# A change to a kernel

A Trainium2 kernel in raw Bass. Each change is traced through the code before it is run; then its result is given, and at the end why.

## The inputs

From the reference program:

~~~python
D_MODEL = 1024
BATCH = 1
SEQ = 512
DEPTH = 2
DEC_BATCH = 8
DEC_SEQ = 1
PAST_LEN = 512
PAGE_SIZE = 128
N_A_LAYERS = DEPTH // 2
N_B_LAYERS = DEPTH - N_A_LAYERS
CHUNK = 128
D_GM = 3 * D_MODEL
N_SGU_GROUPS = 8
SGU_GROUP = D_GM // N_SGU_GROUPS
N_HEADS = 8
HEAD_DIM = D_MODEL // (2 * N_HEADS)
V_DIM = 2 * HEAD_DIM
Q_BLOCK = 128
N_EXPERT_GROUPS = 4
EXPERTS_PER_GROUP = 4
N_EXPERTS = N_EXPERT_GROUPS * EXPERTS_PER_GROUP
TOP_K_INNER = 2
D_EXPERT = 256
RMS_EPS = 1e-6
MASK_VALUE = -1e30
kernel_name = 'yoco_gmlp_diffattn_hmoe_step'
F32 = jnp.float32
~~~

The reference program's inputs, by name, type and shape:

~~~text
x_prompt: float32 [1, 512, 1024]
x_sample: float32 [8, 1, 1024]
cache_k: float32 [40, 128, 8, 2, 64]
cache_v: float32 [40, 128, 8, 128]
page_table: int32 [8, 4]
norm_mix: float32 [2, 1024]
norm_ffn: float32 [2, 1024]
w_uv: float32 [1, 1024, 6144]
sgu_gain: float32 [1, 3072]
w_sgu: float32 [1, 8, 128, 128]
b_sgu: float32 [1, 8, 128]
w_gmlp_o: float32 [1, 3072, 1024]
norm_kv: float32 [1024]
w_k: float32 [1024, 1024]
w_v: float32 [1024, 1024]
w_q: float32 [1, 1024, 1024]
lam_q: float32 [1, 2, 64]
lam_k: float32 [1, 2, 64]
subln_gain: float32 [1, 128]
w_attn_o: float32 [1, 1024, 1024]
w_router_group: float32 [2, 1024, 4]
b_router_group: float32 [2, 4]
w_router_expert: float32 [2, 4, 1024, 4]
b_router_expert: float32 [2, 4, 4]
w_e_gate: float32 [2, 16, 1024, 256]
w_e_up: float32 [2, 16, 1024, 256]
w_e_down: float32 [2, 16, 256, 1024]
norm_final: float32 [1024]
~~~

## The kernel

This version passes the check below. Parts that the changes do not touch are left out, as marked.

~~~python
import math
from contextlib import ExitStack
import concourse.bass as bass
from concourse import mybir
F32 = mybir.dt.float32
F32R = mybir.dt.float32r
I32 = mybir.dt.int32
ALU = mybir.AluOpType
ACT = mybir.ActivationFunctionType
AX_X = mybir.AxisListType.X
P = 128
D = 1024
DC = D // P
SEQ = 512
NB = 8
T = SEQ + NB
HALF = T // 2
NT = SEQ // P
DG = 3 * D
GC = DG // P
# ... lines 21 to 25 left out
NEG = 4
TOPK = 2
DE = 256
EPS = 1e-6
PAGES = 4
# ... lines 31 to 34 left out
SLOTS = 128
# ... lines 36 to 44 left out
AO0 = VP0 + NB * PAGES // 2
MOE1 = AO0 + 4
END = MOE1 + 3 * NE
UVC, GOC, KVQC, AOC = 0, 2 * GC, 2 * GC + 3 * DC, 2 * GC + 6 * DC
# ... lines 49 to 56 left out
EARLY = 24
# ... lines 58 to 64 stand in the diff
    p = np.arange(P)[:, None]
# ... lines 66 to 112 left out
def vector_tiles(n):
    return () if n in (2, 4) else (1, 3)
def scalar_tiles(n):
    return [t for t in range(5) if t not in vector_tiles(n)]
# ... lines 117 to 119 left out
    return sum(loads_per_block(c) for c in range(b % RING, b + 1, RING))
def done(chunk):
    return chunk + 2
def plain(ap):
    return ap.bitcast(F32)
def build(nc, a, out):
    ctx = ExitStack()
    placed = {}
    def sb(name, shape, dt=F32):
        placed[name] = -(-nc.sbuf_base // 32) * 32
        return ctx.enter_context(nc.sbuf_tensor(name, shape, dt))
    def parts_in(name, shape):
        return nc.alloc_sbuf_tensor_at(name + "_parts", shape, F32R, offset=placed[name])
    def sem(name):
        return ctx.enter_context(nc.semaphore(name))
    def sems(stage, names):
        return [sem(f"{stage}_{n}") for n in names.split()]
    with ctx:
        x = sb("x", [P, 5, D])
        hT = sb("hT", [P, DC, T])
        ring = sb("ring", [P, RING, SLOTW])
        U = sb("U", [P, GC * T])
        V = sb("V", [P, GC * T])
# ... lines 143 to 146 left out
        ident, ones = c_["ident"], c_["ones"]
        gains = sb("gains", [P, 5, DC])
        sgain = sb("sgain", [P, GC])
# ... lines 150 to 155 stand in the diff
        pt = sb("pt", [1, NB * PAGES], I32)
        ss = sb("ss", [P, 5])
        rstd = sb("rstd", [P, 5])
        root = sb("root", [P, 40])
        vtmp = sb("vtmp", [P, 2, T])
        x_parts = parts_in("x", [P, 5 * D])
        hT_parts = parts_in("hT", [P, DC, T])
# ... lines 163 to 165 left out
        ps = ctx.enter_context(nc.psum_tensor("ps", [P, 8, 512], F32))
        def take(region, at, shape):
            n = math.prod(shape)
            ap = region[:, at:at + n]
            if len(shape) == 2:
                ap = ap.rearrange("p (a b) -> p a b", a=shape[0])
            if len(shape) == 3:
                ap = ap.rearrange("p (a b c) -> p a b c", a=shape[0], b=shape[1])
            return ap
        hTflat = hT[:, :, :].rearrange("p j t -> p (j t)")
        xflat = x[:, :, :].rearrange("p t f -> p (t f)")
        hh = take(x_parts, 0, (DC, T))
        sqs = take(xflat, DC * T, (NT, P))
        v8sq, v8n, v8g = (xflat[:, DC * T + k * GC * NB:DC * T + (k + 1) * GC * NB] for k in range(3))
        bsg = take(vtmp[:, :, :].rearrange("p a t -> p (a t)"), 0, (NG, P))
# ... lines 181 to 187 stand in the diff
        hid = take(U, e1 + 4 * SLOTS, (2, 2, SLOTS))
# ... lines 189 to 194 stand in the diff
        tok8 = take(U, 5 * D + DC * T, (3, D))[0:NB]
        assert 5 * D + DC * T + 3 * D <= GC * T
        otok = take(U, NT * D, (NT, D))
# ... lines 198 to 239 left out
        oh = take(V_parts, 0, (DC, T))
# ... lines 241 to 259 left out
        for name, shape in (("l", (5, 20)), ("eg", (5, NEG)), ("cand", (5, NEG)), ("oh", (5, NEG)),
# ... lines 261 to 266 left out
            R[name] = take(V, r0, shape)
            r0 += math.prod(shape)
        assert r0 <= NT * DG
# ... lines 270 to 277 stand in the diff
        h_dram = nc.dram_tensor("h_dram", [T, D], F32, kind="Internal").ap()
        pairs_dram = nc.dram_tensor("pairs_dram", [TOPK * T, D], F32, kind="Internal").ap()
        q_dram = nc.dram_tensor("q_dram", [NB, D], F32, kind="Internal").ap()
        own_dram = nc.dram_tensor("own_dram", [NB, 2 * NH], F32, kind="Internal").ap()
        loaded = [sem(f"loaded{s}") for s in range(RING)]
        ld_x = [sem(f"ld_x{t}") for t in range(5)]
        again_x = sem("again_x")
        ld_c, ld_w, ld_pt, ld_bs = sem("ld_c"), sem("ld_w"), sem("ld_pt"), sem("ld_bs")
        (prep_init, prep_tp, prep_v, prep_lam, prep_lame) = sems(
            "prep", "init tp v lam lame")
        chain = sem("chain")
        (norm_sq_a, norm_sq_v, norm_var, norm_root, norm_rs, norm_xn, norm_tp, norm_ev) = sems(
            "norm", "sq_a sq_v var root rs xn tp ev")
        mm = sem("mm")
        split_hi, split_lo = sem("split_hi"), sem("split_lo")
        norm_hi, norm_lo, u_hi, u_lo = sem("norm_hi"), sem("norm_lo"), sem("u_hi"), sem("u_lo")
        ld_past = sem("ld_past")
        rows_out = sem("rows_out")
        att_lo = sem("att_lo")
        (uv_gelu, uv_tp, uv_ev, uv_sq) = sems(
# ... lines 298 to 305 stand in the diff
            "moe", "lg rt ex mk cum idx put at tab who xs0 hi lo xh xl ht he ld0 ld1 tp tev gu silu hid dn ya yv st0 st1 gat0 gat1 gat2 "
            "gat3 gat4 comb over")
        gathered = [moe_gat0, moe_gat1, moe_gat2, moe_gat3, moe_gat4]
        ovfs = [{k: sem(f"ovf{n}_{k}") for k in "ld pe dve act st".split()} for n in range(2)]
        (kvq_cp, kvq_tp, kvq_ev, kvq_kst0, kvq_kst1, kvq_vst, kvq_qst, kvq_qld0, kvq_qld1) = sems(
            "kvq", "cp tp ev kst0 kst1 vst qst qld0 qld1")
        (att_bias, att_qk, att_neg, att_ex, att_a, att_tp, att_aT, att_pv, att_o, att_var,
         att_root, att_on, att_tp2, att_ev) = sems(
            "att", "bias qk neg ex a tp aT pv o var root on tp2 ev")
        (dec_prod, dec_red, dec_own, dec_ownr, dec_tp, dec_max0, dec_max, dec_ex, dec_c, dec_aTp, dec_aT, dec_pv,
         dec_o, dec_otp, dec_sq, dec_root, dec_o2, dec_otp2, dec_ev, dec_vown, dec_diag, dec_dt) = sems(
# ... lines 317 to 320 left out
        def link(eng, ins):
            ins.then_inc(chain, 1)
            chained[0] += 1
            eng.wait_ge(chain, chained[0])
# ... lines 325 to 328 left out
        def low_parts(b, half):
            return take(ring_parts[:, b % RING, :], 0, (DC, 256))[:, :, half * P:(half + 1) * P]
        def rows_of(t):
            return P if t < NT else NB
        def cols_of(t):
            return slice(t * P, t * P + rows_of(t))
# ... lines 335 to 355 left out
        def _(sp):
# ... lines 357 to 398 left out
            def experts(base, layer, behind):
# ... lines 400 to 409 left out
                load(base + 4, wd[0], (2, D))
# ... lines 411 to 417 stand in the diff
                with sp.Fori(0, 6) as i:
# ... lines 419 to 462 left out
            for t in range(5):
                dst = out["y_prompt"][0, t * P:(t + 1) * P, :] if t < NT else out["y_sample"][:, 0, :]
                sp.wait_ge(fin_y, t + 1)
                sp.dma_start(dst, xn[0:rows_of(t), t].rearrange("p c f -> p (c f)")).then_inc(fin_st, 16)
# ... lines 467 to 472 stand in the diff
                .then_inc(ld_bs, 16)
# ... lines 474 to 478 left out
            g.wait_ge(mm, done(GOC - 1))
            g.wait_ge(gate_vt, 2)
            for t in range(5):
                src = a["x_prompt"][0, t * P:(t + 1) * P, :] if t < NT else a["x_sample"][:, 0, :]
                g.dma_start(x[0:rows_of(t), t, :], src).then_inc(again_x, 16)
            g.wait_ge(gate_v8, 2)
# ... lines 485 to 491 stand in the diff
                g.wait_ge(moe_who, layer + 1)
                def gather(k):
# ... lines 494 to 500 stand in the diff
                    g.wait_ge(moe_ya, before + k + 1)
                    g.wait_ge(moe_yv, before + k + 1)
                    g.indirect_dma_start(
                        pairs_dram, bass.IndirectOffsetOnAxis(ap=idx_i[0:SLOTS, NE + k:NE + k + 1], axis=0),
                        ye[0:SLOTS, k % 2, :], None,
                        bounds_check=TOPK * T - 1, oob_is_err=False).then_inc((moe_st0, moe_st1)[k % 2], 16)
# ... lines 507 to 557 left out
        def _(s):
            s.dma_start(K[:, :], a["geometry"]).then_inc(ld_c, 16)
            mats = [(gains[:, 0:2, :], a["norm_mix"].rearrange("l (p c) -> p l c", c=DC)),
                    (gains[:, 2:4, :], a["norm_ffn"].rearrange("l (p c) -> p l c", c=DC)),
# ... lines 562 to 570 stand in the diff
                    (w00[:, 1, :], a["b_sgu"][0, :, 0:1].rearrange("g o -> o g").broadcast_to([P, NG])),
# ... lines 572 to 574 left out
            for dst, src in mats:
                s.dma_start(dst, src, allow_slow_non_contiguous=True).then_inc(ld_w, 16)
            assert len(mats) == N_SMALL
            s.dma_start(pt[:, :], a["page_table"].rearrange("(o b) p -> o (b p)", o=1)).then_inc(ld_pt, 16)
            def high(chunk, b, half, i=0, per=0, gain=None):
                slot_loaded(s, b, i)
                if not (isinstance(i, int) and chunk < 2):
                    s.wait_ge(mm, i * per + done(chunk - 2))
# ... lines 583 to 586 left out
                for c in range(DC):
                    ins = s.activation(wh[:, chunk % 2, c, :], w[:, c, :], ACT.Copy,
                                       scale=gains[:, gain, c:c + 1])
                ins.then_inc(split_hi, 1)
            def norm_high(n, evs, to):
                for t in range(5):
                    s.wait_ge(norm_ev, evs + min(2 * t + 2, 9))
                    s.activation(to[:, :, cols_of(t)], hT[:, :, cols_of(t)], ACT.Copy).then_inc(norm_hi, 1)
            def norm_a(n, ready, normed=True):
                for t in scalar_tiles(n):
                    ready(s, t)
                    r = rows_of(t)
                    s.activation(xn[0:r, t].rearrange("p c f -> p (c f)"), x[0:r, t, :], ACT.Square,
                                 accum_out=ss[0:r, t:t + 1]).then_inc(norm_sq_a, 1)
                s.wait_ge(norm_var, n + 1)
                s.activation(root[:, 0:5], ss[:, :], ACT.Sqrt).then_inc(norm_root, 1)
                if normed:
                    s.wait_ge(norm_rs, n + 1)
                    for t in range(5):
                        r = rows_of(t)
                        s.activation(xn[0:r, t], x[0:r, t, :].rearrange("p (f c) -> p c f", c=DC), ACT.Copy,
                                     scale=rstd[0:r, t:t + 1]).then_inc(norm_xn, 1)
# ... lines 609 to 641 left out
            for c in range(GC):
# ... lines 643 to 648 left out
                if c == 0:
                    s.wait_ge(gate_var, 1)
                    s.activation(gss[:, 1], gss[:, 0], ACT.Sqrt).then_inc(gate_root, 1)
# ... lines 652 to 659 left out
            def copy_out(chunk, n, before):
                s.wait_ge(mm, done(chunk))
                if before + n >= 2:
# ... lines 663 to 673 stand in the diff
                s.activation(R["eg"], R["eg"], ACT.Exp).then_inc(moe_ex, 1)
# ... lines 675 to 732 left out
                with s.If(n_ovf > 0):
# ... lines 734 to 737 left out
                    for t in range(5):
                        s.dma_start(xn[0:rows_of(t), t].rearrange("p c f -> p (c f)"),
                                    h_dram[t * P:t * P + rows_of(t), :]).then_inc(o["ld"], 16)
                    with s.Fori(0, OVF) as t:
# ... lines 742 to 749 left out
                        s.wait_ge(o["pe"], t * 5 + 5)
# ... lines 751 to 760 stand in the diff
            for n in range(3 * DC):
# ... lines 762 to 769 left out
                s.wait_ge(mm, done(KVQC + n))
# ... lines 771 to 792 left out
            for k in range(steps + 2):
# ... lines 794 to 809 left out
                if k >= 2:
# ... lines 811 to 813 left out
                    s.activation(otok[:, q, h * P:(h + 1) * P], ps[:, 6 + n % 2, 0:P], ACT.Copy,
                                 scale=rz[:, n % 4, 0:1])
                    if n >= 1:
                        s.wait_ge(att_o, n)
                    s.activation(osq, ps[:, 6 + n % 2, 0:P], ACT.Square, scale=rz[:, n % 4, 0:1],
                                 accum_out=oss[:, q, h:h + 1]).then_inc(att_o, 1)
# ... lines 820 to 834 left out
            for t in range(NT):
                for half in range(2):
                    s.wait_ge(att_tp2, 2 * t + half + 1)
                    s.activation(oh[:, 4 * half:4 * half + 4, t * P:(t + 1) * P],
                                 ps[:, (2 * t + half) % 4, :].rearrange("p (c f) -> p c f", c=4), ACT.Copy,
                                 scale=subg[:, 0:1]).then_inc(att_ev, 1)
                if t == 0:
                    s.wait_ge(dec_sq, 1)
                    s.activation(dsm[0:64, 9:10], dsm[0:64, 8:9], ACT.Sqrt).then_inc(dec_root, 1)
            s.wait_ge(dec_otp2, 1)
            s.activation(oh[:, :, SEQ:T], ps[:, 7, 0:NB * NH].rearrange("p (b h) -> p h b", b=NB), ACT.Copy,
                         scale=subg[:, 0:1]).then_inc(dec_ev, 1)
            high(AOC, AO0, 0)
# ... lines 848 to 856 stand in the diff
        def _(pe):
            def product(chunk, pair, w, rhs_h, rhs_l, i=0, first=True, last=True):
                pe.wait_ge(split_lo, i * 12 + (chunk + 1))
                for c in range(DC):
                    for half in range(2):
                        to = ps[:, 2 * pair + half, 0:HALF]
                        x_h = rhs_h(c, half)
                        pe.matmul(to, wh[:, chunk % 2, c, :], x_h, start=first and c == 0, stop=False)
                        pe.matmul(to, w[:, c, :], x_h, start=False, stop=False)
                        ins = pe.matmul(to, wh[:, chunk % 2, c, :], rhs_l(c, half),
                                        start=False, stop=last and c == DC - 1)
                ins.then_inc(mm, 1)
            def of(t):
                return lambda c, half: t[:, c, half * HALF:(half + 1) * HALF]
            def turn(src, bank, sbank, prompt=True):
                if prompt:
# ... lines 873 to 889 stand in the diff
                        for c in range(DC):
                            ins = pe.transpose(ps[:, 4, c * NB:(c + 1) * NB], xn[0:r, t, c, :], ident[0:r, 0:r])
                        ins.then_inc(norm_tp, 1)
                        continue
                    for half in range(2):
                        if t >= 2:
                            pe.wait_ge(norm_ev, evs + 2 * (t - 2) + half + 1)
                        for c in range(4):
# ... lines 898 to 906 stand in the diff
            for g in range(NG):
                ins = pe.transpose(ps[:, 5 + g // 4, (g % 4) * P:(g % 4 + 1) * P], w_st[:, g, :], ident)
            ins = pe.transpose(ps[:, 7, 0:GC], sg_st, ident[0:GC, 0:GC])
            ins.then_inc(prep_tp, 1)
            pe.wait_ge(norm_lo, 5)
            pe.sem_inc(mm, 1)
# ... lines 913 to 935 left out
            for c in range(GC):
                pe.wait_ge(uv_gelu, GC + c)
                product(GC + c, c % 2, low_parts(UV0 + (GC + c) // 2, c % 2), of(hh), of(hT_parts))
                if c == 0:
                    pe.wait_ge(gate_v8, 1)
                    pe.matmul(ps[:, 5, 0:GC * NB], ones, v8sq, start=True, stop=True).then_inc(gate_vt, 1)
                if c >= 2:
                    spatial(c - 2)
            spatial(GC - 2)
# ... lines 945 to 953 stand in the diff
                for k in range(GC):
                    ins = pe.transpose(ps[0:NB, 2 + k // 4, (k % 4) * P:(k % 4 + 1) * P], v8n[:, k * NB:(k + 1) * NB],
                                       ident)
                ins.then_inc(gate_vt, 1)
            for n in range(DC):
                if n >= 2:
                    pe.wait_ge(back_cp, n - 1)
                if n == 1:
                    pe.wait_ge(gate_v8, 2)
                for kb in range(3):
                    if n == 0:
                        pe.wait_ge(u_lo, 8 * kb + 8)
                    product(GOC + 3 * n + kb, n % 2, low_parts(GO0 + n // 2 * 3 + kb, n % 2),
                            lambda c, half: uh[:, 8 * kb + c, half * HALF:(half + 1) * HALF],
                            lambda c, half: ul[:, 8 * kb + c, half * HALF:(half + 1) * HALF],
# ... lines 969 to 977 stand in the diff
                counts = ps[:, 6, 0:6 * NE]
# ... lines 979 to 988 left out
                def turn_rows(i, k):
                    pe.wait_ge((moe_ld0, moe_ld1)[k % 2], i * 16 + (8 * before + k // 2 * 16 + 16))
                    if not (isinstance(i, int) and k == 0):
# ... lines 992 to 998 stand in the diff
# ... lines 999 to 1055 left out
                with pe.If(n_ovf > 0):
                    with pe.Fori(0, OVF) as t:
# ... lines 1058 to 1064 left out
                        pe.wait_ge(o["dve"], t * 7 + 3)
# ... lines 1066 to 1078 stand in the diff
                            w = ow[:, f // 2, :].rearrange("p (c n) -> p c n", c=DC)
# ... lines 1080 to 1086 left out
                        for half in range(2):
                            for f in range(2):
# ... lines 1089 to 1098 stand in the diff
                pe.wait_ge(kvq_cp, n + 1)
# ... lines 1100 to 1102 left out
                turn(src, 4 + n % 2, 6 + n % 2, kind > 0).then_inc(kvq_tp, 1)
# ... lines 1104 to 1113 left out
            for k in range(steps + 3):
# ... lines 1115 to 1154 left out
                if k in DEC_STEPS:
                    n = DEC_STEPS.index(k)
                    pair, c = divmod(n, PAGES)
# ... lines 1158 to 1186 left out
            pe.transpose(ps[:, 7, 0:64], do64, ident[0:64, 0:64]).then_inc(dec_otp2, 1)
            pe.wait_ge(att_lo, 2 * NT + 1)
            for n in range(DC):
                if n >= 2:
                    pe.wait_ge(back_cp, DC + n - 1)
# ... lines 1192 to 1200 stand in the diff
            def norm_v(n, ready, gain, into, normed=True):
                for t in vector_tiles(n):
# ... lines 1203 to 1220 stand in the diff
                        for g_row, dst in zip(gain, into):
                            if t < NT:
                                src = ps[:, 2 * (t % 2) + half, :].rearrange("p (c f) -> p c f", c=4)
                                to = dst[:, 4 * half:4 * half + 4, t * P:(t + 1) * P]
                                gb = gains[:, g_row or 0, 4 * half:4 * half + 4].unsqueeze(2)\
                                    .broadcast_to([P, 4, P])
                            else:
                                src = ps[:, 4, 0:DC * NB].rearrange("p (c f) -> p c f", c=DC)
                                to = dst[:, :, SEQ:T]
                                gb = gains[:, g_row or 0, :].unsqueeze(2).broadcast_to([P, DC, NB])
                            if g_row is None:
                                e.tensor_copy(to, src).then_inc(norm_ev, 1)
                            else:
                                e.tensor_tensor(to, src, gb, ALU.mult).then_inc(norm_ev, 1)
# ... lines 1235 to 1252 left out
            norm_v(0, lambda q, t: q.wait_ge(ld_x[t], 16), [0], [hT])
# ... lines 1254 to 1257 left out
            for half in range(2):
                e.tensor_tensor(wT[:, 4 * half:4 * half + 4, :],
# ... lines 1260 to 1270 stand in the diff
            e.wait_ge(prep_lame, 1)
# ... lines 1272 to 1274 left out
            e.sem_inc(uv_ev, 1)
# ... lines 1276 to 1310 left out
            def gate(j):
# ... lines 1312 to 1316 left out
                to = ps[:, 4 + j % 4, :]
# ... lines 1318 to 1321 left out
                e.tensor_tensor(u[:, j, 0:SEQ], to, u[:, j, 0:SEQ], ALU.mult).then_inc(gate_uv, 1)
# ... lines 1323 to 1325 left out
            for c in range(GC):
                n = GC + c + 1
                low(n, UV0 + n // 2, n % 2)
                if c == 0:
# ... lines 1330 to 1335 stand in the diff
                    gated_low(c - 5)
# ... lines 1337 to 1343 left out
            e.wait_ge(gate_vt, 2)
# ... lines 1345 to 1363 stand in the diff
                o, before = ovfs[layer], layer * NE
                grow = 2 + layer
                L, oh, cand = R["l"], R["oh"], R["cand"]
# ... lines 1367 to 1373 left out
                iota = c_["iota"].unsqueeze(1).broadcast_to([P, 5, NEG])
                iota99 = c_["iota99"].unsqueeze(1).broadcast_to([P, 5, NEG])
# ... lines 1376 to 1385 stand in the diff
                link(e, e.tensor_tensor(
                    R["pick"].rearrange("p t (k g) -> p t k g", g=NEG),
# ... lines 1388 to 1400 left out
                    link(e, e.tensor_scalar(R["mm"][:, j, NT, :], R["mm"][:, j, NT, :], c_["valid"], None, ALU.mult))
                link(e, e.tensor_tensor(R["m"][:, 0:5], R["mm"][:, 0], R["mm"][:, 1], ALU.add))
                for t in range(5):
                    ins = e.tensor_tensor(R["before"][:, t + 1], R["before"][:, t], R["m"][:, t], ALU.add)
# ... lines 1405 to 1408 left out
                    e.tensor_tensor(of_slot[:, j, :, 0], R["mm"][:, j],
                                    c_["token"].unsqueeze(2).broadcast_to([P, 5, NE]), ALU.mult)
                    e.tensor_tensor(of_slot[:, j, :, 1], R["mm"][:, j],
                                    c_["place"][:, 5 * j:5 * j + 5].unsqueeze(2).broadcast_to([P, 5, NE]), ALU.mult)
                e.wait_ge(moe_cum, layer + 1)
                cnt, pos = R["cp"][:, 5], R["cp"][:, 0:5]
                link(e, e.tensor_copy(R["cp"], ps[:, 6, 0:6 * NE].rearrange("p (t k) -> p t k", t=6)))
# ... lines 1416 to 1498 left out
                    link(e, e.tensor_tensor(R["mm"][:, j], R["mm"][:, j], R["ge"], ALU.mult))
                    link(e, e.tensor_reduce(slot_f[:, :, j], R["mm"][:, j], AX_X, ALU.add))
# ... lines 1501 to 1516 left out
                link(e, e.tensor_reduce(R["of"][:, 1:1 + OVF], R["oe"], AX_X, ALU.add))
                link(e, e.tensor_reduce(R["of"][:, 0:1], R["ov"][0:1], AX_X, ALU.add))
                e.tensor_copy(ovf_i[:, :], R["of"])
# ... lines 1520 to 1526 left out
                with e.If(n_ovf > 0):
                    with e.Fori(0, OVF) as t:
# ... lines 1529 to 1534 left out
                        e.tensor_scalar(ov_place[:, :], ps[:, 3, 0:1], float(NOBODY), None, ALU.add).then_inc(o["dve"], 1)
# ... lines 1536 to 1542 stand in the diff
                                        ps[:, 0:2, 0:4 * SLOTS].rearrange("p h (c s) -> p h c s", c=4), gainx,
# ... lines 1544 to 1550 left out
                for t in range(5):
                    r = rows_of(t)
                    e.wait_ge(gathered[t], 16 * (layer + 1))
                    link(e, e.scalar_tensor_tensor(x[0:r, t, :], yg[0:r, t, 0, :], pair_w[0:r, t, 0:1], x[0:r, t, :],
# ... lines 1555 to 1561 stand in the diff
            low(KVQC, KVQ0, 0, gain=1)
# ... lines 1563 to 1656 left out
            for t in range(NT):
# ... lines 1658 to 1666 left out
                e.tensor_scalar(dsm[0:64, 8:9], dsm[0:64, 7:8], 1.0 / P, EPS, ALU.mult, ALU.add).then_inc(dec_sq, 1)
# ... lines 1668 to 1670 left out
            for t in range(NT):
                for half in range(2):
                    e.wait_ge(att_ev, 2 * t + half + 1)
                    at = (slice(None), slice(4 * half, 4 * half + 4), slice(t * P, (t + 1) * P))
                    e.scalar_tensor_tensor(hT_parts[at],
                                           ps[:, (2 * t + half) % 4, :].rearrange("p (c f) -> p c f", c=4),
                                           subg[:, 0:1], plain(oh[at]), ALU.mult, ALU.subtract).then_inc(att_lo, 1)
# ... lines 1678 to 1683 stand in the diff
                    low(AOC + n + 1, AO0 + (n + 1) // 2, (n + 1) % 2)
# ... lines 1685 to 1692 stand in the diff
            e.wait_ge(ld_bs, 32)
            for t in range(5):
                r = rows_of(t)
                e.scalar_tensor_tensor(xn[0:r, t].rearrange("p c f -> p (c f)"), x[0:r, t, :],
                                       rstd[0:r, t:t + 1], gfin[0:r, :], ALU.mult, ALU.mult).then_inc(fin_y, 1)
# ... lines 1698 to 1717 left out
~~~

## The check

Each version is built for the chip and then run in the instruction-level simulator with its race detector on. The run must end, and the outputs must be finite and agree with the reference within bounds. A version can fail by a data race, a semaphore race, a deadlock, NaN or inf, wrong values, a read of memory that it has not written, or a refusal by the build. The simulator fills memory that was never written with NaN and refuses most reads of bytes that still belong to an earlier tile.

## Change 1, to the kernel above

~~~diff
--- before.py
+++ after.py
@@ -58,7 +58,8 @@
 DEC_TURN = NB * PAGES - EARLY + 1
 DEC_JOIN = NH * NT - 2 * NB - 1
 DEC_STEPS = [DEC_JOIN + 1 + n for n in range(2 * NB)]
-N_SMALL = 15
+N_SMALL = 12
+N_ROUTER = 11
 def geometry():
     import numpy as np
     k = np.zeros((P, NCONST), np.float32)
@@ -150,6 +151,7 @@
         wT = sb("wT", [P, NG, P])
         wr = sb("wr", [P, 2, DC, 20])
         rbias = sb("rbias", [P, 2, 20])
+        wgain = sb("wgain", [P, 2, DC])
         w00 = sb("w00", [P, 2, NG])
         subg = sb("subg", [P, 1])
         neglam = sb("neglam", [P, 1])
@@ -181,7 +183,9 @@
         u = take(U, 0, (GC, T))
         xn = take(U, 0, (5, DC, P))
         e0 = 5 * D
-        xs = take(U, e0, (2, DC, P))
+        xnat = take(U, 0, (5, D))
+        xs = take(U, e0, (2, D))
+        xs_turned = xs.rearrange("p k (f c) -> p k c f", c=DC)
         xsT = take(U, e0 + 2 * D, (2, DC, SLOTS))
         e1 = e0 + 2 * D + 2 * DC * SLOTS
         sg = take(U, e1, (2, 2, SLOTS))
@@ -189,6 +193,11 @@
         sgt = take(U, e1, (2, DE))
         ye = take(U, e1 + 8 * SLOTS, (2, D))
         assert e1 + 8 * SLOTS + 2 * D <= GC * T
+        xT_go = take(hTflat, DG, (2, T))
+        xT_ao = take(U, e1 + 8 * SLOTS, (2, T))
+        sq_go = take(wT[:, :, :].rearrange("p g t -> p (g t)"), 0, (DC, P))
+        sq_ao = take(U, e1 + 8 * SLOTS + 2 * T + 5 * DC, (DC, P))
+        ss8s = (take(hTflat, DG + 2 * T, (5, DC)), take(U, e1 + 8 * SLOTS + 2 * T, (5, DC)))
         vtok = take(U, 0, (NT, D))
         ktok = take(U, NT * D, (2, 512))
         kvqh = take(U_parts, 5 * D, (DC, T))
@@ -270,8 +279,6 @@
         for name in ("oend", "oe", "oe2", "of"):
             R[name] = R[name][0:1]
         w_st = take(V, D, (NG, P))
-        wre_st = V[:, 2 * D:2 * D + 256].rearrange("p (l g f) -> p l g f", l=2, g=NEG)
-        wrg_st = V[:, 2 * D + 256:2 * D + 320].rearrange("p (l f) -> p l f", l=2)
         sg_st = V[0:GC, 2 * D + 320:2 * D + 448]
         lam_st = take(V, 2 * D + 448, (2, 2 * HD))
         lam_s = V[:, 2 * D + 704:2 * D + 712]
@@ -298,8 +305,9 @@
             "uv", "gelu tp ev sq")
         (gate_var, gate_root, gate_rs, gate_vn, gate_vs, gate_sp, gate_uv, gate_vt, gate_v8, gate_out) = sems(
             "gate", "var root rs vn vs sp uv vt v8 out")
-        (back_cp, back_tp, back_add) = sems(
-            "back", "cp tp add")
+        (back_cp, back_tp, back_add, back_xt, back_xe, back_sq) = sems(
+            "back", "cp tp add xt xe sq")
+        ld_r, prep_r = sem("ld_r"), sem("prep_r")
         (moe_lg, moe_rt, moe_ex, moe_mk, moe_cum, moe_idx, moe_put, moe_at, moe_tab, moe_who, moe_xs0, moe_hi, moe_lo, moe_xh, moe_xl, moe_ht, moe_he, moe_ld0, moe_ld1, moe_tp, moe_tev, moe_gu,
          moe_silu, moe_hid, moe_dn, moe_ya, moe_yv, moe_st0, moe_st1, moe_gat0, moe_gat1, moe_gat2, moe_gat3,
          moe_gat4, moe_comb, moe_over) = sems(
@@ -411,7 +419,7 @@
                 for t in range(5):
                     sp.wait_ge(norm_xn, 5 * (1 + 2 * layer) + t + 1)
                     sp.dma_start(h_dram[t * P:t * P + rows_of(t), :],
-                                 xn[0:rows_of(t), t].rearrange("p c f -> p (c f)")).then_inc(moe_put, 16)
+                                 xnat[0:rows_of(t), t, :]).then_inc(moe_put, 16)
                 load(base + 5, wg[2], (DC, DE))
                 load(base + 6, wu[2], (DC, DE))
                 load(base + 7, wd[1], (2, D))
@@ -467,6 +475,16 @@
             sp.wait_ge(fin_st, 16 * 5)
         @block.gpsimd
         def _(g):
+            g.wait_ge(mm, done(0))
+            g.dma_start(wgain[:, :, :], a["norm_ffn"].rearrange("l (c p) -> p l c", p=P),
+                        allow_slow_non_contiguous=True).then_inc(ld_r, 16)
+            for l in range(2):
+                g.dma_start(wr[:, l, :, 0:NEG], a["w_router_group"][l].rearrange("(c p) g -> p c g", p=P),
+                            allow_slow_non_contiguous=True).then_inc(ld_r, 16)
+                for q in range(NEG):
+                    g.dma_start(wr[:, l, :, NEG + 4 * q:NEG + 4 * q + 4],
+                                a["w_router_expert"][l, q].rearrange("(c p) e -> p c e", p=P),
+                                allow_slow_non_contiguous=True).then_inc(ld_r, 16)
             g.wait_ge(uv_ev, GC + 1)
             g.dma_start(bsg.rearrange("p g t -> p (g t)"),
                         a["b_sgu"][0].rearrange("(o g) t -> o (g t)", o=1).broadcast_to([P, NG * P]))\
@@ -485,7 +503,7 @@
             g.dma_start(out["gmlp_v_sample"][0, :, 0, :], VS).then_inc(gate_out, 16)
             def moe_rows(layer):
                 before = layer * NE
-                g.wait_ge(norm_ev, 18 + 18 * layer)
+                g.wait_ge(mm, done((AOC + DC if layer else KVQC) - 1))
                 g.memset(xs, 0.0).then_inc(moe_xs0, 1)
                 g.wait_ge(moe_xs0, layer + 1)
                 g.wait_ge(moe_put, 16 * 5 * (layer + 1))
@@ -494,7 +512,7 @@
                     if k >= 2:
                         g.wait_ge(moe_tp, before + k - 1)
                     g.indirect_dma_start(
-                        xs[0:SLOTS, k % 2].rearrange("p c f -> p (c f)"), None, h_dram,
+                        xs[0:SLOTS, k % 2], None, h_dram,
                         bass.IndirectOffsetOnAxis(ap=idx_i[0:SLOTS, k:k + 1], axis=0),
                         bounds_check=T - 1, oob_is_err=False).then_inc((moe_ld0, moe_ld1)[k % 2], 16)
                 def scatter(k):
@@ -562,9 +580,6 @@
                     (gains[:, 4, :], a["norm_kv"].rearrange("(p c) -> p c", c=DC)),
                     (sg_st, a["sgu_gain"].rearrange("o (j p) -> (o j) p", p=P)),
                     (w_st, a["w_sgu"][0].rearrange("g t s -> t g s")),
-                    (wrg_st, a["w_router_group"].rearrange("l (p c) g -> p l (c g)", c=DC)),
-                    (wre_st[:, 0], a["w_router_expert"][0].rearrange("g (p c) e -> p g (c e)", c=DC)),
-                    (wre_st[:, 1], a["w_router_expert"][1].rearrange("g (p c) e -> p g (c e)", c=DC)),
                     (rbias[:, :, 0:NEG], bcast_rows(a["b_router_group"], "l g -> (l g)", P, 2)),
                     (rbias[:, :, NEG:20], bcast_rows(a["b_router_expert"], "l g e -> (l g e)", P, 2)),
                     (w00[:, 0, :], a["w_sgu"][0, :, 0, 0:1].rearrange("g o -> o g").broadcast_to([P, NG])),
@@ -663,11 +678,42 @@
                     s.wait_ge(back_tp, before + n - 1)
                 s.activation(vtmp[:, n % 2, :].rearrange("p (h t) -> p h t", h=2),
                              ps[:, 2 * (n % 2):2 * (n % 2) + 2, 0:HALF], ACT.Copy).then_inc(back_cp, 1)
+            def x_evac(layer, n):
+                to = (xT_go, xT_ao)[layer]
+                s.wait_ge(back_xt, DC * layer + n + 1)
+                if n >= 2:
+                    s.wait_ge(moe_lg, DC * layer + n - 1)
+                s.activation(to[:, n % 2, 0:SEQ], ps[:, 5, :], ACT.Copy)
+                s.activation(to[:, n % 2, SEQ:T], ps[:, 6, 256:256 + NB], ACT.Copy).then_inc(back_xe, 1)
+            def x_squares(layer, n):
+                s.wait_ge(back_add, DC * layer + n + 1)
+                s.wait_ge(back_sq, DC * layer + n)
+                for t in range(3 if n == DC - 1 else 0, 5):
+                    r = rows_of(t)
+                    ins = s.activation((sq_go, sq_ao)[layer][0:r, t, :], x[0:r, t, n * P:(n + 1) * P], ACT.Square,
+                                       accum_out=ss8s[layer][0:r, t, n:n + 1])
+                ins.then_inc(back_sq, 1)
+            def moe_norm_a(layer):
+                s.wait_ge(norm_var, 2 * layer + 2)
+                s.activation(root[:, 0:5], ss[:, :], ACT.Sqrt).then_inc(norm_root, 1)
+                if layer == 1:
+                    s.wait_ge(rows_out, 16 * NT)
+                s.wait_ge(norm_rs, 2 * layer + 2)
+                for t in range(5):
+                    r = rows_of(t)
+                    s.activation(xnat[0:r, t, :], x[0:r, t, :], ACT.Copy, scale=rstd[0:r, t:t + 1]).then_inc(norm_xn, 1)
             for m in range(2, 3 * DC):
                 if m + 1 < 3 * DC:
                     high(GOC + m + 1, GO0 + (m + 1) // 6 * 3 + (m + 1) % 3, (m + 1) // 3 % 2)
+                if m == 3 * DC - 2:
+                    s.activation(root[:, 8:9], ones[:, 0:1], ACT.Sqrt)
                 if m % 3 == 2:
+                    if m >= 5:
+                        x_evac(0, m // 3 - 1)
+                        x_squares(0, m // 3 - 1)
                     copy_out(GOC + m, m // 3, 0)
+            x_evac(0, DC - 1)
+            x_squares(0, DC - 1)
             def moe_a(layer):
                 o, before = ovfs[layer], layer * NE
                 s.wait_ge(moe_rt, 2 * layer + 1)
@@ -751,10 +797,10 @@
                         s.activation(ye[0:SLOTS, 0, 0:512], ps[0:SLOTS, 4, :], ACT.Copy).then_inc(o["act"], 1)
                         s.wait_ge(o["st"], t * 16 + 16)
                 s.sem_inc(moe_over, 1)
-            norm_a(1, lambda e, t: e.wait_ge(back_add, DC) if t == 0 else None)
+            moe_norm_a(0)
             moe_a(0)
             norm_a(2, lambda e, t: e.wait_ge(moe_comb, t + 1))
-            norm_high(2, 18, kvqh)
+            norm_high(2, 9, kvqh)
             high(KVQC, KVQ0, 0, gain=1)
             kout = out["k_prompt"].rearrange("b g s h m d -> (b g) s (h m d)")
             kst = (kvq_kst0, kvq_kst1)
@@ -848,9 +894,19 @@
             for n in range(DC):
                 if n + 1 < DC:
                     high(AOC + n + 1, AO0 + (n + 1) // 2, (n + 1) % 2)
+                if n >= 3:
+                    x_evac(1, n - 3)
+                    x_squares(1, n - 3)
                 copy_out(AOC + n, n, DC)
-            s.wait_ge(rows_out, 16 * NT)
-            norm_a(3, lambda e, t: e.wait_ge(back_add, 2 * DC) if t == 0 else None)
+                if n == DC - 2:
+                    s.activation(root[:, 8:9], ones[:, 0:1], ACT.Sqrt)
+            x_evac(1, DC - 3)
+            x_evac(1, DC - 2)
+            x_squares(1, DC - 3)
+            x_evac(1, DC - 1)
+            x_squares(1, DC - 2)
+            x_squares(1, DC - 1)
+            moe_norm_a(1)
             moe_a(1)
             norm_a(4, lambda e, t: e.wait_ge(moe_comb, 5 + t + 1), normed=False)
         @block.tensor
@@ -873,17 +929,8 @@
                     for t in range(NT):
                         pe.transpose(ps[:, bank, t * P:(t + 1) * P], src[:, t * P:(t + 1) * P], ident)
                 return pe.transpose(ps[0:NB, sbank, 0:P], src[:, SEQ:T], ident)
-            def norm_t(n, evs, layer=None):
-                def logits(t):
-                    pe.wait_ge(norm_ev, evs + min(2 * t + 2, 9))
-                    for c in range(DC):
-                        ins = pe.matmul(ps[0:rows_of(t), 5, t * 20:(t + 1) * 20], hT[:, c, cols_of(t)],
-                                        wr[:, layer, c, :], start=c == 0, stop=c == DC - 1)
-                    if t == NT:
-                        ins.then_inc(moe_lg, 1)
+            def norm_t(n, evs):
                 for t in range(5):
-                    if layer is not None and t >= 2:
-                        logits(t - 2)
                     pe.wait_ge(norm_xn, 5 * n + t + 1)
                     r = rows_of(t)
                     if t == NT:
@@ -898,9 +945,6 @@
                             ins = pe.transpose(ps[:, 2 * (t % 2) + half, c * P:(c + 1) * P],
                                                xn[:, t, 4 * half + c, :], ident)
                         ins.then_inc(norm_tp, 1)
-                if layer is not None:
-                    logits(NT - 1)
-                    logits(NT)
             pe.wait_ge(ld_c, 16)
             norm_t(0, 0)
             pe.wait_ge(ld_w, 16 * N_SMALL)
@@ -945,9 +989,25 @@
             spatial(GC - 1)
             def turn_back(n, before):
                 pe.wait_ge(back_cp, before + n + 1)
-                if n >= 2:
-                    pe.wait_ge(back_add, before + n - 1)
-                turn(vtmp[:, n % 2, :], 4 + n % 2, 6 + n % 2).then_inc(back_tp, 1)
+                if n >= 1:
+                    pe.wait_ge(back_add, before + n)
+                turn(vtmp[:, n % 2, :], 4, 6).then_inc(back_tp, 1)
+            def turn_x(n, layer):
+                pe.wait_ge(back_add, DC * layer + n + 1)
+                if n >= 1:
+                    pe.wait_ge(back_xe, DC * layer + n)
+                for t in range(NT):
+                    pe.transpose(ps[:, 5, t * P:(t + 1) * P], x[:, t, n * P:(n + 1) * P], ident)
+                pe.transpose(ps[:, 6, 256:256 + NB], x[0:NB, NT, n * P:(n + 1) * P], ident[0:NB, 0:NB])\
+                    .then_inc(back_xt, 1)
+            def logits(n, layer):
+                if n == 0:
+                    pe.wait_ge(prep_r, 1)
+                pe.wait_ge(back_xe, DC * layer + n + 1)
+                for t in (0, 1, 2, 4, 3):
+                    ins = pe.matmul(ps[0:rows_of(t), 7, t * 20:(t + 1) * 20], (xT_go, xT_ao)[layer][:, n % 2, cols_of(t)],
+                                    wr[:, layer, n, :], start=n == 0 and t == 0, stop=n == DC - 1 and t == 3)
+                ins.then_inc(moe_lg, 1)
             def turn_v8():
                 pe.wait_ge(gate_uv, GC)
                 pe.wait_ge(gate_vs, 1)
@@ -969,9 +1029,11 @@
                             first=kb == 0, last=kb == 2)
                     if n == 0 and kb == 1:
                         turn_v8()
-                if n >= 1:
-                    turn_back(n - 1, 0)
+                    if n >= 1:
+                        (turn_back, turn_x, logits)[kb](n - 1, 0)
             turn_back(DC - 1, 0)
+            turn_x(DC - 1, 0)
+            logits(DC - 1, 0)
             def moe_t(layer):
                 o, before = ovfs[layer], layer * NE
                 pe.wait_ge(moe_mk, layer + 1)
@@ -992,7 +1054,7 @@
                         pe.wait_ge(moe_tev, i * 2 + (before + k))
                     for c in range(DC):
                         ins = pe.transpose(ps[:, c // 4, (c % 4) * SLOTS:(c % 4 + 1) * SLOTS],
-                                           xs[0:SLOTS, k % 2, c, :], ident[0:SLOTS, 0:SLOTS])
+                                           xs_turned[0:SLOTS, k % 2, c, :], ident[0:SLOTS, 0:SLOTS])
                     ins.then_inc(moe_tp, 1)
                 def gate_up(i, k):
                     q = k % 2
@@ -1066,13 +1128,12 @@
                         for half in range(2):
                             for n in range(5):
                                 ins = pe.matmul(ps[:, half, :], at_slot[0:rows_of(n), 0, n, :],
-                                                xn[0:rows_of(n), n].rearrange("p c f -> p (c f)")
-                                                [:, half * 512:(half + 1) * 512], start=n == 0, stop=n == 4)
+                                                xnat[0:rows_of(n), n, half * 512:(half + 1) * 512], start=n == 0, stop=n == 4)
                         ins.then_inc(o["pe"], 1)
                         pe.wait_ge(o["dve"], t * 7 + 4)
                         for c in range(DC):
                             ins = pe.transpose(ps[:, c // 4, (c % 4) * SLOTS:(c % 4 + 1) * SLOTS],
-                                               xs[0:SLOTS, 0, c, :], ident[0:SLOTS, 0:SLOTS])
+                                               xs_turned[0:SLOTS, 0, c, :], ident[0:SLOTS, 0:SLOTS])
                         ins.then_inc(o["pe"], 1)
                         pe.wait_ge(o["dve"], t * 7 + 5)
                         for f in range(4):
@@ -1089,10 +1150,8 @@
                                 ins = pe.matmul(ps[0:SLOTS, 4 + half, :], hid[:, 0, f, :],
                                                 w[:, f, half * 512:(half + 1) * 512], start=f == 0, stop=f == 1)
                         ins.then_inc(o["pe"], 1)
-            norm_t(1, 9, 0)
-            pe.wait_ge(norm_ev, 18)
             moe_t(0)
-            norm_t(2, 18)
+            norm_t(2, 9)
             pe.wait_ge(norm_lo, 10)
             def turn_kvq(n):
                 kind, h = divmod(n, DC)
@@ -1192,9 +1251,16 @@
                 product(AOC + n, n % 2, low_parts(AO0 + n // 2, n % 2), of(oh), of(hT_parts))
                 if n >= 1:
                     turn_back(n - 1, DC)
+                if n >= 2:
+                    turn_x(n - 2, 1)
+                if n >= 3:
+                    logits(n - 3, 1)
             turn_back(DC - 1, DC)
-            norm_t(3, 27, 1)
-            pe.wait_ge(norm_ev, 36)
+            logits(DC - 3, 1)
+            turn_x(DC - 2, 1)
+            logits(DC - 2, 1)
+            turn_x(DC - 1, 1)
+            logits(DC - 1, 1)
             moe_t(1)
         @block.vector
         def _(e):
@@ -1203,18 +1269,16 @@
                     ready(e, t)
                     e.tensor_tensor_reduce(xn[:, t].rearrange("p c f -> p (c f)"), x[:, t, :], x[:, t, :], 1.0, 0.0,
                                            ALU.mult, ALU.add, ss[:, t:t + 1]).then_inc(norm_sq_v, 1)
-                e.wait_ge(norm_sq_a, sum(len(scalar_tiles(m)) for m in range(n + 1)))
-                e.wait_ge(norm_sq_v, sum(len(vector_tiles(m)) for m in range(n + 1)))
+                e.wait_ge(norm_sq_a, sum(len(scalar_tiles(m)) for m in range(0, n + 1, 2)))
+                e.wait_ge(norm_sq_v, sum(len(vector_tiles(m)) for m in range(0, n + 1, 2)))
                 e.tensor_scalar(ss[:, :], ss[:, :], 1.0 / D, EPS, ALU.mult, ALU.add).then_inc(norm_var, 1)
                 e.wait_ge(norm_root, n + 1)
                 e.reciprocal(rstd[:, :], root[:, 0:5]).then_inc(norm_rs, 1)
                 if not normed:
                     return
-                if n == 1:
-                    e.wait_ge(gate_out, 16)
                 if n == 0:
                     e.wait_ge(ld_w, 16 * N_SMALL)
-                before = 9 * n
+                before = 9 * (n // 2)
                 for t in range(5):
                     for half in range(2 if t < NT else 1):
                         e.wait_ge(norm_tp, before + 2 * t + half + 1)
@@ -1260,11 +1324,6 @@
                                 ps[:, 5 + half, :].rearrange("p (g t) -> p g t", g=4),
                                 c_["causal"].unsqueeze(1).broadcast_to([P, 4, P]), ALU.mult)
             e.tensor_copy(sgain[:, :], ps[:, 7, 0:GC])
-            for layer in range(2):
-                e.tensor_copy(wr[:, layer, :, 0:NEG], wrg_st[:, layer, :].rearrange("p (c g) -> p c g", c=DC))
-                for q in range(NEG):
-                    e.tensor_copy(wr[:, layer, :, NEG + 4 * q:NEG + 4 * q + 4],
-                                  wre_st[:, layer, q, :].rearrange("p (c k) -> p c k", c=DC))
             link(e, e.tensor_tensor(lam_st[:, 0, :], lam_st[:, 0, :], lam_st[:, 1, :], ALU.mult))
             e.tensor_reduce(lam_s[:, 0:2], lam_st[:, 0, :].rearrange("p (m d) -> p m d", m=2), AX_X, ALU.add)\
                 .then_inc(prep_lam, 1)
@@ -1330,6 +1389,12 @@
                     v_norm()
                 if c == 1:
                     v8_gate()
+                if c == 2:
+                    e.wait_ge(ld_r, 16 * N_ROUTER)
+                    e.tensor_tensor(wr[:, :, :, :].rearrange("p l c k -> p (l c) k"),
+                                    wr[:, :, :, :].rearrange("p l c k -> p (l c) k"),
+                                    wgain[:, :, :].rearrange("p l c -> p (l c)").unsqueeze(2)
+                                    .broadcast_to([P, 2 * DC, 20]), ALU.mult).then_inc(prep_r, 1)
                 if c >= 3:
                     gate(c - 3)
                 if c >= 5:
@@ -1345,19 +1410,33 @@
             for k in range(6):
                 ins = e.tensor_copy(VS[:, k * 512:(k + 1) * 512], ps[0:NB, 2 + k, :])
             ins.then_inc(gate_v8, 1)
-            def add_chunk(n, q):
-                e.tensor_tensor(x[:, 0:NT, n], x[:, 0:NT, n], ps[:, 4 + q, :].rearrange("p (t f) -> p t f", t=NT),
+            def add_chunk(n):
+                e.tensor_tensor(x[:, 0:NT, n], x[:, 0:NT, n], ps[:, 4, :].rearrange("p (t f) -> p t f", t=NT),
                                 ALU.add)
-                e.tensor_tensor(x[0:NB, NT, n], x[0:NB, NT, n], ps[0:NB, 6 + q, 0:P], ALU.add)\
+                e.tensor_tensor(x[0:NB, NT, n], x[0:NB, NT, n], ps[0:NB, 6, 0:P], ALU.add)\
                     .then_inc(back_add, 1)
+            def moe_norm_v(layer):
+                last = slice((DC - 1) * P, D)
+                e.wait_ge(back_add, DC * (layer + 1))
+                for t in range(3):
+                    ins = e.tensor_tensor_reduce((sq_go, sq_ao)[layer][:, 5 + t, :], x[:, t, last], x[:, t, last], 1.0, 0.0,
+                                                 ALU.mult, ALU.add, ss8s[layer][:, t, DC - 1:DC])
+                link(e, ins)
+                e.wait_ge(back_sq, DC * (layer + 1))
+                link(e, e.tensor_reduce(ss[:, :], ss8s[layer], AX_X, ALU.add))
+                e.tensor_scalar(ss[:, :], ss[:, :], 1.0 / D, EPS, ALU.mult, ALU.add).then_inc(norm_var, 1)
+                e.wait_ge(norm_root, 2 * layer + 2)
+                link(e, e.reciprocal(rstd[:, :], root[:, 0:5]))
+                e.sem_inc(norm_rs, 1)
             def back_chunk(n, before):
                 e.wait_ge(back_tp, before + n + 1)
-                add_chunk(slice(n * P, (n + 1) * P), n % 2)
+                add_chunk(slice(n * P, (n + 1) * P))
+            e.memset(ss8s[0], 1.0)
             e.wait_ge(again_x, 16 * 5)
             for m in range(2, 3 * DC):
                 if m + 1 < 3 * DC:
                     low(GOC + m + 1, GO0 + (m + 1) // 6 * 3 + (m + 1) % 3, (m + 1) // 3 % 2)
-                if m % 3 == 2 and m > 2:
+                if m % 3 == 1 and m > 2:
                     back_chunk(m // 3 - 1, 0)
             back_chunk(DC - 1, 0)
             def moe_v(layer):
@@ -1376,10 +1455,14 @@
                 e.memset(R["m"][:, 5, :], 0.0)
                 e.memset(R["before"][:, 0, :], 0.0)
                 link(e, e.memset(R["l"][:, NT, :], 0.0))
-                e.wait_ge(moe_lg, layer + 1)
-                e.tensor_tensor(L[:, 0:NT, :], ps[:, 5, 0:NT * 20].rearrange("p (t k) -> p t k", t=NT),
-                                rbias[:, layer, :].unsqueeze(1).broadcast_to([P, NT, 20]), ALU.add)
-                link(e, e.tensor_tensor(L[0:NB, NT, :], ps[0:NB, 5, NT * 20:5 * 20], rbias[0:NB, layer, :], ALU.add))
+                e.wait_ge(moe_lg, DC * (layer + 1))
+                for t in range(5):
+                    r = rows_of(t)
+                    ins = e.scalar_tensor_tensor(L[0:r, t, :], ps[0:r, 7, t * 20:(t + 1) * 20], rstd[0:r, t:t + 1],
+                                                 rbias[0:r, layer, :], ALU.mult, ALU.add)
+                link(e, ins)
+                if layer == 0:
+                    e.wait_ge(gate_out, 16)
                 first_max(L[:, :, 0:NEG], R["gmax"], oh)
                 e.tensor_tensor(R["eg"], L[:, :, 0:NEG],
                                 R["gmax"].unsqueeze(2).broadcast_to([P, 5, NEG]), ALU.subtract).then_inc(moe_rt, 1)
@@ -1536,7 +1619,7 @@
                         e.tensor_tensor(at_slot[:, 0], at_slot[:, 0], at_slot[:, 1], ALU.add).then_inc(o["dve"], 1)
                         e.wait_ge(o["pe"], t * 5 + 2)
                         e.tensor_scalar(ov_rel, ov_rel, float(-SLOTS), None, ALU.add)
-                        e.tensor_copy(xs[0:SLOTS, 0].rearrange("p c f -> p (c f)"),
+                        e.tensor_copy(xs[0:SLOTS, 0],
                                       ps[:, 0:2, :].rearrange("p h f -> p (h f)")).then_inc(o["dve"], 1)
                         e.wait_ge(o["pe"], t * 5 + 3)
                         e.tensor_tensor(xsT[:, 0].rearrange("p (h c) s -> p h c s", h=2),
@@ -1555,7 +1638,7 @@
                                                    ALU.mult, ALU.add))
                     e.scalar_tensor_tensor(x[0:r, t, :], yg[0:r, t, 1, :], pair_w[0:r, t, 1:2], x[0:r, t, :],
                                            ALU.mult, ALU.add).then_inc(moe_comb, 1)
-            norm_v(1, lambda q, t: q.wait_ge(back_add, DC), [2], [hT])
+            moe_norm_v(0)
             moe_v(0)
             norm_v(2, lambda q, t: q.wait_ge(moe_comb, t + 1), [None], [hT])
             norm_low(5, kvqh)
@@ -1678,6 +1761,7 @@
             e.wait_ge(dec_ev, 1)
             e.scalar_tensor_tensor(hT_parts[:, :, SEQ:T], ps[:, 7, 0:NB * NH].rearrange("p (b h) -> p h b", b=NB),
                                    subg[:, 0:1], plain(oh[:, :, SEQ:T]), ALU.mult, ALU.subtract).then_inc(att_lo, 1)
+            e.memset(ss8s[1], 1.0)
             low(AOC, AO0, 0)
             for n in range(DC):
                 if n + 1 < DC:
@@ -1685,8 +1769,7 @@
                 if n >= 1:
                     back_chunk(n - 1, DC)
             back_chunk(DC - 1, DC)
-            e.wait_ge(rows_out, 16 * NT)
-            norm_v(3, lambda q, t: q.wait_ge(back_add, 2 * DC), [3], [hT])
+            moe_norm_v(1)
             moe_v(1)
             norm_v(4, lambda q, t: q.wait_ge(moe_comb, 5 + t + 1), [], [], normed=False)
             e.wait_ge(norm_rs, 5)
~~~

### Trace

1. Hunks in order.
- Constants: `N_SMALL` 15→12, `N_ROUTER` 11.
- Buffers: `wgain`; `xnat`, `xs` natural, `xs_turned`; `xT_go`, `ss8s[0]` in `hTflat`; `xT_ao`, `sq_ao`, `ss8s[1]` in `U`; `sq_go` on `wT`; router staging dropped.
- Semaphores `back_xt`, `back_xe`, `back_sq`, `ld_r`, `prep_r`.
- SP stores `xnat` to `h_dram`.
- GpSimd loads `wgain` and `wr`; `moe_rows` waits on `mm`.
- ACT: `x_evac`, `x_squares`, `moe_norm_a`, warm-up Sqrt into `root[:, 8:9]`.
- PE: `turn_back` fixed to banks 4 and 6, `turn_x` banks 5 and 6, `logits` bank 7; `norm_t(1)` and `norm_t(3)` gone.
- DVE: counts over even n, router scaling, `add_chunk`, `moe_norm_v`, logits read from bank 7, `gate_out` moved, `rows_out` wait dropped.

2. Sizes. hT holds 8*520 = 4160 words. `xT_go` is 3072..4112 and `ss8s[0]` 4112..4152, so both fit. In `U`, e1 = 5120+2048+2048 = 9216; `xT_ao` is 10240..11280, `ss8s[1]` 11280..11320, `sq_ao` 11320..12344, under 24*520 = 12480. `sq` rows used are 0..4 by ACT and 5..7 by DVE, eight of eight.

3. Loads. Three entries leave `mats`, so 15-3 = 12 matches the assert. GpSimd issues 1 + 2*(1+4) = 11 loads on `ld_r`, and `e.wait_ge(ld_r, 16 * N_ROUTER)` asks for all 176. `wr` columns 0..3 and 4..19 are thereby written before the multiply. `prep_r` rises to 1 and `logits(0)` waits for it. Both `wgain` and `wr` use "(c p)", which matches `x[:, t, n * P:(n + 1) * P]`.

4. Does the norm numbering still add up? `norm_var`, `norm_root` and `norm_rs` rise once each for n = 0, moe 0, 2, moe 1, 4; `moe_norm_a` waits for 2 and 4, and the tail for `norm_rs` 5. `norm_xn` reaches 10 after moe 0 and 20 after moe 1, matching SP's 6..10 and 16..20. Transposes now occur for n = 0 and 2 only, and `before = 9 * (n // 2)` with `norm_t(2, 9)` and `norm_high(2, 9, kvqh)` gives 9. The sums over even m count 3, 8, 13 on ACT. These agree.

5. Does anything read unset rows? `ss8s` rows 8..127 of tile 4 would be unset, but `e.memset(ss8s[0], 1.0)` and `e.memset(ss8s[1], 1.0)` precede the `back_add` increments that ACT waits for. Column 7 comes from DVE for t = 0..2 (`link`) and from ACT for t = 3, 4 (`back_sq`). Every column is set before `tensor_reduce`.

6. Accumulation in bank 7. Only `n == 0 and t == 0` starts, writing 128 partitions. The Trainium skill's PSUM page states that the first matmul clears the written-bits of the whole bank over the quadrants it writes; the other 20-column ranges then overwrite first and add afterwards. Order (0, 1, 2, 4, 3) ends on t = 3 with stop. The sums are right.

7. Waits that went with removed blocks. `gate_out` now precedes the later hT write of norm 2; `xT_go` starts past `DG` words. `rows_out` stands before the layer 1 `xnat` writes. `xT_ao` and `ss8s[1]` share words with `tok8` (9280..12352, partitions 0..7), whose users are in lines left out, so that place cannot be decided here.

8. Layer 0 and bank 6. Chunk n-1 goes through `(turn_back, turn_x, logits)[kb](n - 1, 0)`. `turn_back(1)` follows `logits(0)`, which waits `back_xe` >= 1, so ACT has finished reading bank 6. `turn_x(0)` waits `back_add` >= 1, so DVE has finished too. For n-1 = 6: `turn_x(6)` waits `back_add` 7 and `logits(6)` waits `back_xe` 7. The last three calls repeat the order. Bank 6 has one user at a time here.

9. Layer 1 uses another order: `turn_back(n - 1, DC)`, then `turn_x(n - 2, 1)`, then `logits(n - 3, 1)`. At n = 2 PE does `turn_back(1)`, which writes `ps[0:NB, 6, 0:P]` and raises `back_tp` to 10. DVE's `back_chunk(1, 8)` waits for exactly 10, and then reads bank 4 and `ps[0:NB, 6, 0:P]`. PE's next work is `turn_x(0)`: it waits `back_add` >= 9, which is chunk 0's addition, and has no `back_xe` wait for n = 0. It writes bank 5 and then `ps[:, 6, 256:256 + NB]`. Does anything hold it until chunk 1 is added (`back_add` 10)? No line does. PE can write bank 6 while DVE reads bank 6, in partitions 0..31.

10. A middle trip, n = 5: `turn_back(4)` raises `back_tp` to 13; DVE starts adding chunk 4. `turn_x(3)` waits `back_add` 12 (chunk 3) and `back_xe` 11 (evacuation of chunk 2). Chunk 4's addition gives 13, which is not asked for. The same pair is open. In the tail `turn_back(7)`, `logits(5)`, `turn_x(6)`: `turn_x(6)` waits `back_add` 15, while DVE adds chunk 7 on the way to 16. Here `logits(5)` waits only `back_xe` 14, so it adds no order.

11. A second pair: at n = 5 ACT does `x_evac(1, 2)`, reading bank 6 at 256..263, after `copy_out` of chunk 4. PE's `turn_back(4)` waits `back_cp` 13 and `back_add` 12, neither of which follows that evacuation; PE has last waited `back_xe` 10 in `logits(1)`. Its write to bank 6 columns 0..127 is unordered with the ACT read.

12. Do disjoint columns excuse this? The bytes differ, 0..127 against 256..263. The Trainium skill's PSUM page says that two engines in one bank and 32-partition quadrant collide even at disjoint columns, and that the rule is to guard by bank. Both accesses include partitions 0..7, so quadrant 0 is shared.

13. Is there a hang in layer 1 first? ACT at trip n waits `back_xt` for `turn_x(n-3)`, done at PE trip n-1; `x_evac(m)` waits `moe_lg` for `logits(m-2)`, an earlier PE trip. In the tail `turn_x(6)` needs evacuation 5, and evacuation 7 needs `logits(5)`, which comes before. All progress.

14. Counts, spaces and arithmetic hold. What is open is bank 6 in layer 1: the fixed bank removes the alternation, and `turn_x(n-2)` follows `turn_back(n-1)` directly while DVE reads. No wait covers it on any schedule. The forecast is a data race reported as a bank conflict; the residual doubt is whether the detector judges by bank or by bytes.

Verdict before the run: it fails with a data race (chance of passing: 22 in 100).

### Result

The version failed with a data race.

~~~text
PsumBankConflict: PSUM bank conflict (core 0): DVE READ(ps) and the earlier PE WRITE(ps) both use PSUM bank 6, partitions 0-31, and nothing orders them: the earlier instruction is PE instruction #6236 and engine DVE is only synchronized with PE instructions through #6231.
Prior Instruction I-9936 :  PE Matmult out=[dt.float32@ps_set+3328:[[4096, 128], [1, 8]]] in=[dt.float32@K_set:[[1542, 8], [1, 8]], dt.float32@x_set+4096:[[5120, 8], [1, 128]]] start_tensor_calc=True stop_tensor_calc=True is_transpose=True tile_size=(32, 128) tile_position=(0, 0)  update:S[back_xt]++1
Current Instruction I-12612 : DVE TensorTensor out=[dt.float32@x_set+4224:[[5120, 8], [1, 128]]] in=[dt.float32@x_set+4224:[[5120, 8], [1, 128]], dt.float32@ps_set+3072:[[4096, 8], [1, 128]]] op=AluOpType.add  update:S[back_add]++1
~~~

## Trying a fix

Step 9 found it: PE #6236 is `turn_x(0, 1)` writing `ps_set+3328`, DVE adds chunk 1 from `ps_set+3072`, and #6231 ends `turn_back(1, DC)`. `turn_x` must wait for the newest addition, `turn_back` for the newest evacuation (step 11). Waits suit: all eight banks are taken.

~~~diff
--- before.py
+++ after.py
@@ -992,7 +992,9 @@
                 if n >= 1:
                     pe.wait_ge(back_add, before + n)
+                if n >= 2:
+                    pe.wait_ge(back_xe, before + n - 1)
                 turn(vtmp[:, n % 2, :], 4, 6).then_inc(back_tp, 1)
             def turn_x(n, layer):
-                pe.wait_ge(back_add, DC * layer + n + 1)
+                pe.wait_ge(back_add, DC * layer + min(n + 1 + layer, DC))
                 if n >= 1:
                     pe.wait_ge(back_xe, DC * layer + n)
~~~

In layer 1 `turn_x(n)` now follows addition n+1, capped at 16, and `turn_back(n)` follows evacuation n-2, so bank 6 has one user at a time. ACT reaches evacuation n-2 after `high`, needing only products and logits already issued, so no cycle appears among printed lines. Layer 0 asks for nothing new. Doubt remains over left-out users of `U`, especially `tok8` and whatever `rows_out` reads, since this fault stopped the run before layer 1's evacuations and second router. Chance of passing: 73 in 100.

The patched version passed the check.

In the code the two waits order bank 6 in both directions, and the pass bears out that the reported race is cured; no run tested either wait alone, nor the patched version on a chip. The `turn_x` wait gives up overlap: bank 5's four transposes also wait for the next chunk's addition, though only the bank 6 one needs it. The forecast's "needing only products and logits" is false: `x_evac` also waits `back_xt`, the `copy_out` and `x_squares` calls before it wait for `back_tp` and `back_add`, and `high` calls `slot_loaded`, whose lines are left out.

## Why change 1 failed

The rule is in the Trainium skill's PSUM page: two engines in one bank and 32-partition quadrant need an order, disjoint columns included. Before the change `turn_back` alternated `4 + n % 2` and `6 + n % 2`, and no `turn_x` used bank 6.

On a chip an actual overlap would harm: that page reports `PSUM_COLLISION` and wrong data for colliding reads (not run).

The trace in hindsight. The forecast was right, and step 9 decided it. Step 10's values (12, 11, 15, 14) recount, as do step 2's offsets and step 4's 3, 8, 13. The result settles step 14's doubt: for two engines in PSUM the checker judges by bank and quadrant, not bytes. Step 11's second pair, ACT's read against `turn_back(4)`, holds in the code but no run shows it; the patched version orders it by `pe.wait_ge(back_xe, before + n - 1)`. Step 7's `tok8` question rested on left-out lines; the patched version passed with those places unchanged.

To carry over. When a change makes a rotating PSUM bank fixed and packs a second user into it, check at every call site, with the real chunk offset, that each write is ordered after the latest reader on another engine of that bank in the quadrants it shares, not only after the one before.
